# A change to a kernel

A Trainium2 kernel in Tile for eight cores. Each change is traced through the code before it is run; then its result is given, and at the end why.

## The inputs

From the reference program:

~~~python
D_MODEL = 1024
BATCH = 1
SEQ = 1024
DEPTH = 2
GRID_W = 64
HEAD_DIM = 64
BLOCK = 128
A_HEADS = 8
A_KV = 2
B_HEADS = 8
B_KV = 2
WINDOW = 128
C_HEADS = 16
NA_ROWS = 8
NA_COLS = 16
MEM_LEN = 256
M_HEADS = 4
M_HEAD_DIM = 128
MEM_W = M_HEADS * M_HEAD_DIM
REL_BUCKETS = 32
REL_MAX_DIST = 128
ROPE_THETA = 10000.0
EPS = 1e-6
MIX_EVEN = A_HEADS * HEAD_DIM + B_HEADS * HEAD_DIM + MEM_W
MIX_ODD = C_HEADS * HEAD_DIM + MEM_W
SPLIT_EVEN = [A_HEADS * HEAD_DIM, A_KV * HEAD_DIM, A_KV * HEAD_DIM,
              B_HEADS * HEAD_DIM, B_KV * HEAD_DIM, B_KV * HEAD_DIM,
              MEM_W, MIX_EVEN]
SPLIT_ODD = [C_HEADS * HEAD_DIM, C_HEADS * HEAD_DIM, C_HEADS * HEAD_DIM,
             MEM_W, MIX_ODD]
IN_EVEN = sum(SPLIT_EVEN)
IN_ODD = sum(SPLIT_ODD)
N_EVEN = (DEPTH + 1) // 2
N_ODD = DEPTH // 2
kernel_name = "hybrid_grid_encoder_block"
_drawn_inputs = setup_float32
def setup_float32(seed: int = 0) -> dict:
    key = jax.random.key(0)
    ks = jax.random.split(key, 16)
    f32 = jnp.float32
    nrm = lambda k, shp: jax.random.normal(k, shp, dtype=f32)
    return {
        "x": nrm(ks[0], (BATCH, SEQ, D_MODEL)),
        "mem": nrm(ks[1], (BATCH, MEM_LEN, D_MODEL)),
        "norm_gain": 1.0 + 0.05 * nrm(ks[2], (DEPTH, D_MODEL)),
        "mem_norm_gain": 1.0 + 0.05 * nrm(ks[3], (D_MODEL,)),
        "w_in_even": nrm(ks[4], (N_EVEN, D_MODEL, IN_EVEN)) * D_MODEL ** -0.5,
        "w_out_even": nrm(ks[5], (N_EVEN, MIX_EVEN, D_MODEL)) * MIX_EVEN ** -0.5,
        "q_norm_a": 1.0 + 0.05 * nrm(ks[6], (N_EVEN, HEAD_DIM)),
        "k_norm_a": 1.0 + 0.05 * nrm(ks[7], (N_EVEN, HEAD_DIM)),
        "sink_b": 0.5 * nrm(ks[8], (N_EVEN, B_HEADS)),
        "rel_bias": 0.5 * nrm(ks[9], (REL_BUCKETS, B_HEADS)),
        "w_in_odd": nrm(ks[10], (N_ODD, D_MODEL, IN_ODD)) * D_MODEL ** -0.5,
        "w_out_odd": nrm(ks[11], (N_ODD, MIX_ODD, D_MODEL)) * MIX_ODD ** -0.5,
        "rpb_c": 0.5 * nrm(ks[12], (N_ODD, C_HEADS, 2 * NA_ROWS - 1, 2 * NA_COLS - 1)),
        "w_mem_kv": nrm(ks[13], (DEPTH, D_MODEL, 2 * MEM_W)) * D_MODEL ** -0.5,
        "final_norm_gain": 1.0 + 0.05 * nrm(ks[14], (D_MODEL,)),
    }
def setup_float32(seed=0):
    import zlib
    import numpy as np
    out = dict(_drawn_inputs(seed))
    spreads = {}
    factors = {'norm_gain': 5.645,
     'mem_norm_gain': 8.0,
     'q_norm_a': 8.0,
     'k_norm_a': 8.0,
     'sink_b': 8.0,
     'rel_bias': 3.356}
    for name, (base, spread) in spreads.items():
        noise = np.random.default_rng([zlib.crc32(name.encode()), seed]).standard_normal(out[name].shape)
        drawn = base * np.exp(spread * noise) if base else spread * noise
        out[name] = __import__('jax').numpy.asarray(drawn.astype(out[name].dtype))
    for name, factor in factors.items():
        out[name] = (out[name] * factor).astype(out[name].dtype)
    return out
def setup_inputs():
    return {k: jnp.asarray(v).astype(jnp.bfloat16) for k, v in setup_float32(0).items()}
~~~

## The kernel

This version passes the check below. Parts that the changes do not touch are left out, as marked.

~~~python
import numpy as np
from concourse import bass, mybir
BF = mybir.dt.bfloat16
F16 = mybir.dt.float16
F32 = mybir.dt.float32
AF = mybir.ActivationFunctionType
ALU = mybir.AluOpType
AX = mybir.AxisListType
EPS = 1e-6
NEG = -1.0e9
GROUPS = [list(range(8))]
def input_shard_spec():
# ... lines 13 to 39 left out
def _c_mask():
    m = np.zeros((128, 2, 12, 3, 32), np.float32)
    for half in range(2):
        for ty, (strip, c0) in enumerate(((3, 32), (1, 8), (0, 0))):
            for r in range(8):
                for c in range(16):
                    row, col = half * 8 + r, strip * 16 + c
                    rs, cs = min(max(row - 4, 0), 8), min(max(col - 8, 0), 48)
                    kr = half * 4 + np.arange(12)
                    kc = c0 + np.arange(32)
                    ok = ((kr >= rs) & (kr < rs + 8))[:, None] & ((kc >= cs) & (kc < cs + 16))[None]
                    m[127 - (r * 16 + c), half, :, ty] = np.where(ok, 0.0, NEG)
    return m.reshape(128, 2304)
def kernel(tc, ins, outs):
    import ml_dtypes
    nc = tc.nc
    out = outs[0]
    bf = lambda a: np.ascontiguousarray(a).astype(ml_dtypes.bfloat16)
    d_rope = nc.inline_tensor(_rope_table(), name="rope_tab")
    d_oh = nc.inline_tensor(bf(_bucket_onehot()), name="bucket_oh")
    d_cm = nc.inline_tensor(bf(_c_mask()), name="c_mask")
    d_flip = nc.inline_tensor(bf(np.eye(128, dtype=np.float32)[::-1]), name="flip")
    d_id = nc.inline_tensor(np.eye(128, dtype=np.float16), name="ident")
    edge = np.zeros((8, 128, 2), np.float32)
    edge[0, :, 0] = NEG
    edge[7, :, 1] = NEG
    d_edge = nc.inline_tensor(edge.reshape(1024, 2), name="edge_tab")
    pid = nc.partition_id()
    from contextlib import ExitStack
    with ExitStack() as st:
# ... lines 70 to 82 stand in the diff
        def W(shape, dt, name, bufs=None, tag=None):
# ... lines 84 to 94 stand in the diff
            for b in held:
                after(d, b)
            return d
        def after(d, b):
            tc.add_manual_dep(
                d.ins, b.ins.name,
                mybir.DependencyInfo(mybir.DependencyClass.Sync, mybir.DependencyReason.DATA),
                reason="this load gives way to an exchange",
            )
        we = ins["w_in_even"][0].rearrange("(k p) n -> p k n", p=128)
        wo_ = ins["w_in_odd"][0].rearrange("(k p) n -> p k n", p=128)
        xt = T([128, 1024], BF, "xt")
        ld(out=xt[:], in_=ins["x"][0])
        gains = T([1, 4, 1024], BF, "gains")
        ld(out=gains[:, 0:2, :], in_=ins["norm_gain"][:, :].rearrange("(o a) d -> o a d", o=1))
        ident = T([128, 128], F16, "ident")
        ld(out=ident[:], in_=d_id[:])
        wkv = T([128, 8, 512], BF, "wkv")
        ld(out=wkv[:, :, 0:256], in_=we[:, :, 512:768])
        rope = T([128, 128], F32, "rope")
        ld(out=rope[:], in_=d_rope[bass.ds(pid * 128, 128), :])
        gqk = T([128, 2, 64], BF, "gqk")
        ld(out=gqk[:, 1, :], in_=ins["k_norm_a"][0].partition_broadcast(128))
        ld(out=wkv[:, :, 256:512], in_=we[:, :, 1280:1536])
        ld(out=gqk[:, 0, :], in_=ins["q_norm_a"][0].partition_broadcast(128))
        ld(out=gains[:, 2, :], in_=ins["mem_norm_gain"][:].rearrange("(o d) -> o d", o=1))
        ld(out=gains[:, 3, :], in_=ins["final_norm_gain"][:].rearrange("(o d) -> o d", o=1))
        wqa = T([128, 8, 512], BF, "wqa")
        ld(out=wqa[:], in_=we[:, :, 0:512])
        memt = T([128, 2, 1024], BF, "memt")
        ld(out=memt[:], in_=ins["mem"][0].rearrange("(j p) d -> p j d", p=128))
        relb = T([33, 8], BF, "relb")
        nc.vector.memset(relb[32:33, :], 1.0)
        ld(out=relb[0:32, :], in_=ins["rel_bias"][:, :])
        ohb = T([33, 512], BF, "ohb")
        ld(out=ohb[:], in_=d_oh[:])
        wm = T([128, 2, 8, 128], BF, "wm")
        for l in range(2):
            ld(out=wm[:, l], in_=ins["w_mem_kv"][l].rearrange("(k p) n -> p k n", p=128))
        wqb = T([128, 8, 512], BF, "wqb")
        wqm = [T([128, 8, 512], BF, "wqm0")]
        edg = T([128, 2], F32, "edg")
        sinkb = T([128, 8], BF, "sinkb")
        flip = T([128, 128], BF, "flip")
        wg0 = T([128, 3, 8, 512], BF, "wg0")
        wout = [T([128, 12, 1024], BF, "wout0")]
        def load_wg(i):
            ld(out=wg0[:, i], in_=we[:, :, 2048 + 512 * i : 2560 + 512 * i])
        def load_wout(l, order=(0, 1, 2)):
            src = ins["w_out_even" if l == 0 else "w_out_odd"][0].rearrange("(k p) n -> p k n", p=128)
            for i in order:
                ld(out=wout[l][:, 4 * i : 4 * i + 4, :], in_=src[:, 4 * i : 4 * i + 4, :])
        ones = T([1, 128], BF, "ones")
# ... lines 148 to 150 left out
        gb = [T([128, 1024], BF, f"gb{i}") for i in range(4)]
        def bcast_gain(i):
            for n in range(2):
                ps = accp()
                nc.tensor.matmul(ps[:], lhsT=ones[:], rhs=gains[:, i, 512 * n : 512 * n + 512], start=True, stop=True)
                if i == 0:
                    nc.vector.tensor_copy(gb[i][:, 512 * n : 512 * n + 512], ps[:])
                else:
                    nc.scalar.copy(gb[i][:, 512 * n : 512 * n + 512], ps[:])
        cgq, cgk = T([128, 2, 64], F32, "cgq"), T([128, 2, 64], F32, "cgk")
        for dst, gi, sc in ((cgk, 1, 8.0), (cgq, 0, 1.0)):
            nc.vector.scalar_tensor_tensor(
                out=dst[:, 0, :], in0=rope[:, 0:64], scalar=sc, in1=gqk[:, gi, :], op0=ALU.mult, op1=ALU.mult
            )
            for a in range(2):
                v = lambda ap: ap.rearrange("p (h a i) -> p h a i", h=2, a=2)
                nc.vector.scalar_tensor_tensor(
# ... lines 168 to 171 left out
                    op0=ALU.mult,
# ... lines 173 to 179 left out
        def norm_rows(src, gain, dst):
            ss = W([128, 1], F32, "nss")
            junk = W([128, 1024], BF, "njunk", bufs=1)
            nc.scalar.activation(junk[:], src, AF.Square, accum_out=ss[:])
            r = rsqrt_sum(ss[:], 1024, 1)
            for n in range(2):
                c = slice(512 * n, 512 * n + 512)
                nc.vector.scalar_tensor_tensor(
                    out=dst[:, c], in0=src[:, c], scalar=r[:], in1=gain[:, c], op0=ALU.mult, op1=ALU.mult
                )
# ... lines 190 to 203 left out
        def transpose8(src, dst):
            pt = tps()
            for n in range(2):
                for k in range(4 * n, 4 * n + 4):
                    nc.tensor.transpose(pt[:, 128 * k : 128 * k + 128], src[:, 128 * k : 128 * k + 128], ident[:])
                v = pt[:, 512 * n : 512 * n + 512].rearrange("p (k t) -> p k t", k=4)
                (nc.vector.tensor_copy if n == 0 else nc.scalar.copy)(dst[:, 4 * n : 4 * n + 4], v)
        def proj(hT, w):
            ps = accp()
            for k in range(8):
                nc.tensor.matmul(ps[:], lhsT=hT[:, k, :], rhs=w[:, k, :], start=(k == 0), stop=(k == 7))
            return ps
        bcast_gain(0)
        h0 = T([128, 1024], F16, "h0")
        norm_rows(xt[:], gb[0][:], h0[:])
        warm = T([128, 512], BF, "warm")
        nc.gpsimd.memset(warm[:], 0.0)
        pw = accp()
        for i in range(7):
            nc.tensor.matmul(pw[:], lhsT=warm[:, 0:128], rhs=warm[:], start=True, stop=True)
        hT0 = T([128, 8, 128], F16, "hT0")
        transpose8(h0, hT0[:])
        def rope_of(ps, nh, cg, add):
            t1 = W([128, nh, 64], F32, f"t1{nh}", bufs=1)
            t2 = W([128, nh, 64], F32, f"t2{nh}", bufs=1)
            nc.vector.tensor_tensor(
                t1[:], ps.rearrange("p (h d) -> p h d", h=nh), cg[:, 0, :].unsqueeze(1).to_broadcast([128, nh, 64]),
                op=ALU.mult,
            )
            cv = cg[:, 1, :].rearrange("p (f a i) -> p f a i", f=2, a=2)
            for a in range(2):
                nc.vector.tensor_tensor(
                    t2[:].rearrange("p h (f a i) -> p h f a i", f=2, a=2)[:, :, :, a, :],
                    ps.rearrange("p (h f a i) -> p h f a i", h=nh, f=2, a=2)[:, :, :, 1 - a, :],
                    cv[:, :, a, :].unsqueeze(1).to_broadcast([128, nh, 2, 16]),
                    op=ALU.mult,
                )
            add(t1[:], t1[:], t2[:], op=ALU.add)
            return t1
        pay = T([128, 512], F16, "pay")
        kk = T([128, 256], F16, "kk")
        pka = accp()
        for k in range(8):
            nc.tensor.matmul(pka[:, 0:128], lhsT=hT0[:, k, :], rhs=wkv[:, k, 0:128], start=(k == 0), stop=(k == 7))
        sq2 = W([128, 128], F32, "sq2", bufs=1)
        ss2 = W([128, 2], F32, "ss2", bufs=1)
        for h in range(2):
            c = slice(64 * h, 64 * h + 64)
            nc.scalar.activation(sq2[:, c], pka[:, c], AF.Square, accum_out=ss2[:, h : h + 1])
        r = rsqrt_sum(ss2[:], 64, 2)
        t = rope_of(pka[:, 0:128], 2, cgk, nc.vector.tensor_tensor)
        nc.vector.tensor_tensor(
            kk[:, 0:128].rearrange("p (h d) -> p h d", h=2), t[:], r[:].unsqueeze(2).to_broadcast([128, 2, 64]),
            op=ALU.mult,
        )
        ps = accp()
        for k in range(8):
            nc.tensor.matmul(ps[:, 0:384], lhsT=hT0[:, k, :], rhs=wkv[:, k, 128:512], start=(k == 0), stop=(k == 7))
        nc.scalar.copy(kk[:, 128:256], ps[:, 128:256])
        nc.scalar.mul(pay[:, 128:256], ps[:, 0:128], 0.5)
        nc.scalar.mul(pay[:, 384:512], ps[:, 256:384], 0.5)
        pt = tps()
        for j in (1, 0):
            nc.tensor.transpose(pt[:, 128 * j : 128 * j + 128], kk[:, 128 * j : 128 * j + 128], ident[:])
        nc.vector.tensor_copy(
            pay[:].rearrange("p (a b c) -> p a b c", a=2, b=2)[:, :, 0, :], pt[:, 0:256].rearrange("p (a c) -> p a c", a=2)
        )
        every = T([128, 10, 512], F16, "every")
        nc.gpsimd.memset(every[:, 0, 256:512], 0.0)
        nc.gpsimd.memset(every[:, 9, 256:512], 0.0)
        with tc.collective(replica_groups=GROUPS, shared_outs=[every[:, 1:9, :]], sems=1) as cc:
            (recv,) = cc.sems
            inc = cc.remote_dma_broadcast_einops(every[:, 1:9, :], pay[:], remote_sem=recv, repeat="R p f -> S p R f")
            cc.wait_inc(recv, 16, acquire=[every[:, 1:9, :]])
        def headpair_view(t):
            return t[:].rearrange("p (t g d) -> p g t d", t=4, g=2)
        def transpose4(src, dst):
            pt = tps()
            for j in range(4):
                nc.tensor.transpose(pt[:, 128 * j : 128 * j + 128], src[:, 128 * j : 128 * j + 128], ident[:])
            nc.vector.tensor_copy(dst, pt[:, 0:512].rearrange("p (t q) -> p t q", t=4))
        ps = proj(hT0, wqa)
# ... lines 286 to 323 stand in the diff
            nc.vector.scalar_tensor_tensor(out=dst, in0=th[:], scalar=1.0, in1=ps, op0=ALU.add, op1=ALU.mult)
# ... lines 325 to 367 stand in the diff
        ld(out=tdr[:].rearrange("h r c -> (h r) c"), in_=tz[:])
        wgm1 = T([128, 8, 512], BF, "wgm1")
        wqm.append(T([128, 8, 512], BF, "wqm1"))
        ld(out=wqm[1][:], in_=wo_[:, :, 3072:3584])
        ld(out=tdr[:, 4:19, 16:47], in_=ins["rpb_c"][0, bass.ds(pid * 2, 2), :, :])
        ld(out=wgm1[:], in_=wo_[:, :, 4608:5120])
        edr = dr.tile([2, 16, 23, 3, 32], BF, name="edr")
        for h in range(2):
            for y in range(3):
                ld(
                    out=edr[h, :, :, y, :],
                    in_=bass.AP(tdr[:].tensor, h * 23 * 64 + 8 * y, [[1, 16], [64, 23], [1, 32]]),
                )
        wqkvg = T([128, 8, 4, 128], BF, "wqkvg")
        def load_qkvg(j):
            ld(out=wqkvg[:, :, j, :], in_=wo_[:, :, bass.ds(pid * 128 + (0, 1024, 2048, 3584)[j], 128)])
        load_qkvg(1)
        load_qkvg(0)
        wout.append(T([128, 12, 1024], BF, "wout1"))
        cmask = T([128, 2304], BF, "cmask")
        biasC = T([128, 2, 2, 12, 3, 32], BF, "biasC")
        def load_biasC():
            ld(out=cmask[:], in_=d_cm[:])
            for h in range(2):
                for half in range(2):
                    ld(
                        out=biasC[:, h, half].rearrange("p a y b -> p (a y b)"),
                        in_=bass.AP(
                            edr[:].tensor, h * 35328 + (0 if half else 384), [[96, 8], [2208, 16], [1, 1152]]
                        ),
                    )
            for h in range(2):
                bc = biasC[:, h].rearrange("p u a y b -> p (u a y b)")
                nc.gpsimd.tensor_tensor(bc, bc, cmask[:], op=ALU.add)
        def evac_on(eng, dst, src):
            if eng == "v":
                nc.vector.tensor_copy(dst, src)
            else:
                nc.scalar.copy(dst, src)
        def transposes(P, n, engs):
            pt = tps()
            for j in range(n):
                nc.tensor.transpose(pt[:, 128 * j : 128 * j + 128], P(j), ident[:])
            PTs = W([128, 1024], F16, "PTs", bufs=3)
            a = 0
            for e, c in engs:
                evac_on(e, PTs[:, a : a + 128 * c], pt[:, a : a + 128 * c])
                a += 128 * c
            return PTs
        def pv(dst, PTs, j0, n, vchunk):
            for j in range(n):
                nc.tensor.matmul(
                    dst, lhsT=PTs[:, 128 * (j0 + j) : 128 * (j0 + j) + 128], rhs=vchunk(j),
                    start=(j == 0), stop=(j == n - 1),
                )
        def recip(dn, n):
            rd = W([128, n], F32, f"rd{n}", bufs=4)
            nc.vector.reciprocal(rd[:], dn)
            return rd
        def gated(dst, acc, rd, gate):
            nc.vector.scalar_tensor_tensor(out=dst, in0=acc, scalar=rd, in1=gate, op0=ALU.mult, op1=ALU.mult)
        def pair_attention(t, L, score, bias, vchunk, engs):
            S = sps()
            Sv = S[:].rearrange("p (g k) -> p g k", g=2)
            for g in range(2):
                q, k = score(g)
                nc.tensor.matmul(Sv[:, g, 0:L], lhsT=q, rhs=k, start=True, stop=False)
            for g in range(2):
                nc.tensor.matmul(Sv[:, g, 0:L], lhsT=flip[:], rhs=bias(g), start=False, stop=True)
            nm = W([128, 2], F32, "nm2", bufs=4)
            nc.vector.tensor_reduce(nm[:], Sv[:, :, 0:L], axis=AX.X, op=ALU.max, negate=True)
            dn = W([128, 2], F32, "dn2", bufs=4)
            P = W([128, 1024], F16, "P", bufs=3)
            for g in range(2):
                nc.scalar.activation(
                    P[:, 512 * g : 512 * g + L], Sv[:, g, 0:L], AF.Exp, bias=nm[:, g : g + 1], scale=1.0,
                    accum_out=dn[:, g : g + 1],
                )
            PTs = transposes(lambda j: P[:, 512 * (j // 3) + 128 * (j % 3) : 512 * (j // 3) + 128 * (j % 3) + 128], 6, engs)
            acc = accp()
            for g in range(2):
# ... lines 449 to 455 stand in the diff
                    nc.tensor.matmul(
                        SS[g][:, 512 * j : 512 * j + 512],
                        lhsT=qaT[64 * g : 64 * g + 64, t, :],
                        rhs=every[64 * g : 64 * g + 64, 1 + 4 * j : 5 + 4 * j, 0:128],
                        start=True,
                        stop=True,
                    )
            for g in range(2):
                h = 4 * g + t
                nm = W([128, 1], F32, "nm", bufs=4)
                nc.vector.tensor_reduce(nm[:], SS[g][:], axis=AX.X, op=ALU.max, negate=True)
                dn = W([128, 1], F32, "dn", bufs=4)
                P = W([128, 1024], F16, "P", bufs=3)
                nc.scalar.activation(P[:], SS[g][:], AF.Exp, bias=nm[:], scale=1.0, accum_out=dn[:])
                PTs = transposes(lambda j: P[:, 128 * j : 128 * j + 128], 8, (("v", 4), ("s", 4)))
                acc = accp()
# ... lines 472 to 493 stand in the diff
            for j in range(2):
                for h in range(4):
                    nc.tensor.transpose(
                        pt[:, 512 * j + 128 * h : 512 * j + 128 * h + 128],
                        mall[:, 4 + h, 256 * l + 128 * j : 256 * l + 128 * j + 128],
                        ident[:],
                    )
            nc.scalar.mul(mvs[l][:].rearrange("p j c -> p (j c)"), pt[:], 0.5)
        def mem_attention(qmT, l, gate, y, yoff):
            S = sps()
            for h in range(4):
                nc.tensor.matmul(
                    S[:, 256 * h : 256 * h + 256], lhsT=qmT[:, h, :], rhs=mall[:, h, 256 * l : 256 * l + 256],
                    start=True, stop=True,
                )
            nm = W([128, 4], F32, "nm4")
            nc.vector.tensor_reduce(nm[:], S[:].rearrange("p (h k) -> p h k", h=4), axis=AX.X, op=ALU.max, negate=True)
            dn = W([128, 4], F32, "dn4")
            P = W([128, 1024], F16, "P", bufs=3)
            for h in range(4):
                nc.scalar.activation(
                    P[:, 256 * h : 256 * h + 256], S[:, 256 * h : 256 * h + 256], AF.Exp, bias=nm[:, h : h + 1],
                    scale=1.0, accum_out=dn[:, h : h + 1],
                )
            PTs = transposes(lambda j: P[:, 128 * j : 128 * j + 128], 8, (("v", 4), ("v", 4)))
            acc = accp()
            for h in range(4):
                pv(acc[:, 128 * h : 128 * h + 128], PTs, 2 * h, 2, lambda j: mvs[l][:, j, 128 * h : 128 * h + 128])
            rd = recip(dn[:], 4)
# ... lines 523 to 544 stand in the diff
        transpose8(h1, hT1[:])
        hall = T([128, 8, 8, 128], F16, "hall")
        with tc.collective(replica_groups=GROUPS, shared_outs=[hall[:]], sems=1) as cc:
            (recv,) = cc.sems
            cc.remote_dma_broadcast_einops(
                hall[:].rearrange("p r k t -> p r (k t)"), hT1[:].rearrange("p k t -> p (k t)"),
                remote_sem=recv, repeat="R p f -> S p R f",
            )
            cc.wait_inc(recv, 16, acquire=[hall[:]])
        qmT1 = mem_queries(hT1, 1)
        gsm = T([128, 512], F16, "gsm")
        ps = proj(hT1, wgm1)
        gate_of(ps[:], gsm[:])
        ym = T([128, 512], F16, "ym")
        mem_attention(qmT1, 1, gsm, ym, 0)
        yTm = T([128, 4, 128], F16, "yTm")
        transpose4(ym, yTm[:])
        load_qkvg(2)
        load_qkvg(3)
        load_biasC()
        qTc = T([128, 2, 4, 128], F16, "qTc")
        kTc = T([128, 1024], F16, "kTc")
        gTc = T([128, 1024], F16, "gTc")
        def projT(j, half):
            ps = accp()
            for k in range(8):
                nc.tensor.matmul(
                    ps[:], lhsT=wqkvg[:, k, j, :], rhs=hall[:, 4 * half : 4 * half + 4, k, :],
                    start=(k == 0), stop=(k == 7),
                )
            return ps
        for half in range(2):
            ps = projT(1, half)
            hold = nc.scalar.copy(kTc[:, 512 * half : 512 * half + 512], ps[:])
        def do_q(half):
# ... lines 580 to 586 stand in the diff
        c0s = (0, 8, 24, 32)
        vs = T([128, 4, 4, 128], F16, "vs")
        vT = T([128, 4, 512], F16, "vT")
        for half in range(2):
            ps = projT(2, half)
            pvw = ps[:].rearrange("p (r c) -> p r c", c=64)
            for s in range(4):
                dst = vT[:, s, 256 * half : 256 * half + 256].rearrange("p (r c) -> p r c", c=32)
                if s % 2:
                    nc.scalar.mul(dst, pvw[:, :, c0s[s] : c0s[s] + 32], 0.5)
                else:
                    nc.vector.tensor_scalar(dst, pvw[:, :, c0s[s] : c0s[s] + 32], 0.5, None, op0=ALU.mult)
        for s2 in range(2):
            pt = tps()
            for j in range(8):
# ... lines 602 to 607 stand in the diff
        held.clear()
# ... lines 609 to 646 stand in the diff
            cc.remote_dma_broadcast_einops(
                yTr[:], yTc[:].rearrange("p (s t) -> p s t", s=8), remote_sem=recv, rearrange="R p S f -> S p R f"
            )
            cc.wait_inc(recv, 16, acquire=[yTr[:]])
        x2 = T([128, 1024], F32, "x2")
        for n in range(2):
            ps = accp()
            for i in range(12):
                k = (8, 9, 10, 11, 0, 1, 2, 3, 4, 5, 6, 7)[i]
                lh = yTm[:, k - 8, :] if k >= 8 else yTr[:, k, :]
                nc.tensor.matmul(
                    ps[:], lhsT=lh, rhs=wout[1][:, k, 512 * n : 512 * n + 512], start=(i == 0), stop=(i == 11)
                )
            nc.vector.tensor_tensor(x2[:, 512 * n : 512 * n + 512], ps[:], x1[:, 512 * n : 512 * n + 512], op=ALU.add)
        ob = T([128, 1024], BF, "ob")
        norm_halves(x2[:], gb[3][:], ob[:])
        oall = T([128, 8, 1024], BF, "oall")
        with tc.collective(replica_groups=GROUPS, shared_outs=[oall[:]], sems=1) as cc:
            (recv,) = cc.sems
            cc.remote_dma_broadcast_einops(oall[:], ob[:], remote_sem=recv, repeat="R p f -> S p R f")
            cc.wait_inc(recv, 16, acquire=[oall[:]])
        nc.sync.dma_start(out=out[0].rearrange("(r p) d -> p r d", p=128), in_=oall[:])
~~~

## The check

Each version is built for the chip and then run in the instruction-level simulator with its race detector on. The run must end, and the outputs must be finite and agree with the reference within bounds. A version can fail by a data race, a semaphore race, a deadlock, NaN or inf, wrong values, a read of memory that it has not written, or a refusal by the build. The simulator fills memory that was never written with NaN and refuses most reads of bytes that still belong to an earlier tile. Tile gives a tile its slot at its first write; tiles of one tag take their slots in the order in which the code first writes them, while other ready work may be reordered; a deadlock over slots is found when the kernel is built.

## Change 1, to the kernel above

~~~diff
--- before.py
+++ after.py
@@ -70,13 +70,12 @@
         cp = st.enter_context(tc.sbuf_pool(name="const", bufs=1))
         wk = st.enter_context(tc.sbuf_pool(name="work", bufs=2))
         pS = st.enter_context(tc.psum_pool(name="pS", bufs=2))
-        pT = st.enter_context(tc.psum_pool(name="pT", bufs=2))
-        pA = st.enter_context(tc.psum_pool(name="pA", bufs=2))
+        pG = st.enter_context(tc.psum_pool(name="pG", bufs=4))
         dr = st.enter_context(tc.tile_pool(name="dram", bufs=1, space=bass.MemoryType.DRAM))
         shared = {
             "wqkvg": "wkv", "wgm1": "wqa", "wqm1": "wqb", "wout1": "wg0", "hall": "wout0", "oall": "wout0",
             "gains": "mall", "x1": "memT", "x2": "memn", "vT": "biasB", "vs": "memt", "qTc": "h0", "kTc": "hT0",
-            "gTc": "xt", "yTc": "h1", "yTr": "hT1", "ob": "h0", "yT0": "cmask",
+            "gTc": "xt", "sbr": "every", "yTc": "h1", "yTr": "hT1", "ob": "h0", "yT0": "cmask",
         }
         def T(shape, dt, name):
             return cp.tile(shape, dt, name=name, tag=shared.get(name, name))
@@ -84,11 +83,11 @@
             kw = {} if bufs is None else {"bufs": bufs}
             return wk.tile(shape, dt, name=name, tag=tag or name, **kw)
         def accp():
-            return pA.tile([128, 512], F32, name="acc", tag="acc")
+            return pG.tile([128, 512], F32, name="acc", tag="G")
         def sps():
             return pS.tile([128, 1024], F32, name="S", tag="S")
         def tps():
-            return pT.tile([128, 1024], F16, name="PT", tag="PT")
+            return pG.tile([128, 1024], F16, name="PT", tag="G")
         held = []
         def ld(**kw):
             d = nc.sync.dma_start(**kw)
@@ -286,38 +285,35 @@
         qa = T([128, 512], F16, "qa")
         sq8 = W([128, 8, 64], F32, "sq8", bufs=1, tag="th")
         nc.scalar.activation(sq8[:].rearrange("p h d -> p (h d)"), ps[:], AF.Square)
-        t = rope_of(ps[:], 8, cgq, nc.gpsimd.tensor_tensor)
         ss8 = W([128, 8], F32, "ss8", bufs=1)
         hold = nc.vector.reduce_sum(ss8[:], sq8[:], axis=AX.X)
         r = rsqrt_sum(ss8[:], 64, 8)
+        t = rope_of(ps[:], 8, cgq, nc.vector.tensor_tensor)
         nc.vector.tensor_tensor(
             headpair_view(qa), t[:].rearrange("p (g t) d -> p g t d", g=2),
             r[:].rearrange("p (g t) -> p g t", g=2).unsqueeze(3).to_broadcast([128, 2, 4, 64]), op=ALU.mult,
         )
         qaT = T([128, 4, 128], F16, "qaT")
         transpose4(qa, qaT[:])
+        gs0 = T([128, 1536], F16, "gs0")
+        ps = accp()
+        nc.tensor.matmul(ps[0:8, :], lhsT=relb[:], rhs=ohb[:], start=True, stop=True)
+        fb = T([8, 512], BF, "fb")
+        nc.vector.tensor_copy(fb[:], ps[0:8, :])
+        fbd = dr.tile([8, 512], BF, name="fbd")
+        biasB = T([128, 8, 385], BF, "biasB")
+        ld(out=fbd[:], in_=fb[:])
         held.append(hold)
         load_wg(0)
         ld(out=wqb[:], in_=we[:, :, 768:1280])
-        held.clear()
-        bcast_gain(2)
-        gs0 = T([128, 1536], F16, "gs0")
-        memn = T([128, 2, 1024], F16, "memn")
-        memT = T([128, 8, 256], F16, "memT")
-        for j in range(2):
-            norm_rows(memt[:, j, :], gb[2][:], memn[:, j, :])
-            transpose8(memn[:, j, :], memT[:, :, 128 * j : 128 * j + 128])
-        mpay = T([128, 512], F16, "mpay")
-        for l in range(2):
-            ps = accp()
-            for k in range(8):
-                nc.tensor.matmul(ps[:, 0:256], lhsT=wm[:, l, k, :], rhs=memT[:, k, :], start=(k == 0), stop=(k == 7))
-            nc.scalar.copy(mpay[:, 256 * l : 256 * l + 256], ps[:, 0:256])
-        mall = T([128, 8, 512], F16, "mall")
-        with tc.collective(replica_groups=GROUPS, shared_outs=[mall[:]], sems=1) as cc:
-            (recv,) = cc.sems
-            cc.remote_dma_broadcast_einops(mall[:], mpay[:], remote_sem=recv, repeat="R p f -> S p R f")
-            cc.wait_inc(recv, 16, acquire=[mall[:]])
+        ld(out=biasB[:, :, 0:384], in_=bass.AP(fbd[:].tensor, 0, [[1, 128], [512, 8], [1, 384]]))
+        ld(out=edg[:], in_=d_edge[bass.ds(pid * 128, 128), :])
+        ld(out=sinkb[:], in_=ins["sink_b"][0].partition_broadcast(128))
+        ld(out=flip[:], in_=d_flip[:])
+        load_wg(2)
+        ld(out=wqm[0][:], in_=we[:, :, 1536:2048])
+        load_wg(1)
+        load_wout(0)
         def gate_of(ps, dst):
             th = W([128, 512], F32, "th", bufs=1)
             nc.scalar.activation(th[:], ps, AF.Tanh, scale=0.5)
@@ -325,43 +321,6 @@
         def gate0(i):
             ps = proj(hT0, wg0[:, i])
             gate_of(ps[:], gs0[:, 512 * i : 512 * i + 512])
-        gate0(0)
-        load_wg(1)
-        ps = accp()
-        nc.tensor.matmul(ps[0:8, :], lhsT=relb[:], rhs=ohb[:], start=True, stop=True)
-        fb = T([8, 512], BF, "fb")
-        nc.vector.tensor_copy(fb[:], ps[0:8, :])
-        fbd = dr.tile([8, 512], BF, name="fbd")
-        ld(out=fbd[:], in_=fb[:])
-        biasB = T([128, 8, 385], BF, "biasB")
-        ld(out=biasB[:, :, 0:384], in_=bass.AP(fbd[:].tensor, 0, [[1, 128], [512, 8], [1, 384]]))
-        ld(out=wqm[0][:], in_=we[:, :, 1536:2048])
-        ld(out=edg[:], in_=d_edge[bass.ds(pid * 128, 128), :])
-        ld(out=flip[:], in_=d_flip[:])
-        ld(out=sinkb[:], in_=ins["sink_b"][0].partition_broadcast(128))
-        load_wg(2)
-        load_wout(0)
-        nc.gpsimd.tensor_copy(biasB[:, :, 384], sinkb[:])
-        nc.vector.tensor_scalar_add(biasB[:, :, 0:128], biasB[:, :, 0:128], edg[:, 0:1])
-        nc.vector.tensor_scalar_add(biasB[:, :, 256:384], biasB[:, :, 256:384], edg[:, 1:2])
-        ps = proj(hT0, wqb)
-        q_ps = ps
-        qb = T([128, 512], F16, "qb")
-        nc.scalar.mul(headpair_view(qb), ps[:].rearrange("p (g t d) -> p g t d", g=2, t=4), 0.125)
-        qbT = T([128, 4, 128], F16, "qbT")
-        transpose4(qb, qbT[:])
-        def mem_queries(hT, l):
-            ps = proj(hT, wqm[l])
-            qm = W([128, 512], F16, "qm")
-            nc.scalar.mul(qm[:], ps[:], 128.0**-0.5)
-            qmT = W([128, 4, 128], F16, "qmT")
-            transpose4(qm, qmT[:])
-            return qmT
-        bcast_gain(1)
-        bcast_gain(3)
-        qmT0 = mem_queries(hT0, 0)
-        gate0(1)
-        gate0(2)
         tz = T([46, 64], BF, "tz")
         nc.gpsimd.memset(tz[:], 0.0)
         tdr = dr.tile([2, 23, 64], BF, name="tdr")
@@ -449,7 +408,7 @@
                 pv(acc[:, 64 * g : 64 * g + 64], PTs, 3 * g, 3, lambda j: vchunk(g, j))
             return acc, recip(dn[:], 2)
         y0 = T([128, 1536], F16, "y0")
-        for t in range(4):
+        def attention_a(t):
             SS = [sps(), sps()]
             for j in range(2):
                 for g in range(2):
@@ -472,22 +431,48 @@
                 pv(acc[:, 0:64], PTs, 0, 8, lambda j: every[:, 1 + j, 128 + 64 * g : 192 + 64 * g])
                 rd = recip(dn[:], 1)
                 gated(y0[:, 64 * h : 64 * h + 64], acc[:, 0:64], rd[:], gs0[:, 64 * h : 64 * h + 64])
-        kwin = T([128, 385], F16, "kwin")
-        vwin = T([128, 3, 128], F16, "vwin")
-        nc.vector.memset(kwin[:, 384:385], 0.0)
-        nc.gpsimd.tensor_copy(kwin[:, 0:384].rearrange("p (a b) -> p a b", a=3), every[:, bass.ds(pid, 3), 256:384])
-        nc.gpsimd.tensor_copy(vwin[:], every[:, bass.ds(pid, 3), 384:512])
-        for t in range(4):
-            acc, rd = pair_attention(
-                t, 385,
-                lambda g: (qbT[64 * g : 64 * g + 64, t, :], kwin[64 * g : 64 * g + 64, :]),
-                lambda g: biasB[:, 4 * g + t, :],
-                lambda g, j: vwin[:, j, 64 * g : 64 * g + 64],
-                (("v", 3), ("s", 3)),
-            )
-            for g in range(2):
-                o = 512 + 64 * (4 * g + t)
-                gated(y0[:, o : o + 64], acc[:, 64 * g : 64 * g + 64], rd[:, g : g + 1], gs0[:, o : o + 64])
+        attention_a(0)
+        gate0(0)
+        bcast_gain(2)
+        bcast_gain(1)
+        bcast_gain(3)
+        memn = T([128, 2, 1024], F16, "memn")
+        memT = T([128, 8, 256], F16, "memT")
+        for j in range(2):
+            norm_rows(memt[:, j, :], gb[2][:], memn[:, j, :])
+            transpose8(memn[:, j, :], memT[:, :, 128 * j : 128 * j + 128])
+        mpay = T([128, 512], F16, "mpay")
+        for l in range(2):
+            ps = accp()
+            for k in range(8):
+                nc.tensor.matmul(ps[:, 0:256], lhsT=wm[:, l, k, :], rhs=memT[:, k, :], start=(k == 0), stop=(k == 7))
+            nc.scalar.copy(mpay[:, 256 * l : 256 * l + 256], ps[:, 0:256])
+        mall = T([128, 8, 512], F16, "mall")
+        with tc.collective(replica_groups=GROUPS, shared_outs=[mall[:]], sems=1) as cc:
+            (recv,) = cc.sems
+            cc.remote_dma_broadcast_einops(mall[:], mpay[:], remote_sem=recv, repeat="R p f -> S p R f")
+            cc.wait_inc(recv, 16, acquire=[mall[:]])
+        attention_a(1)
+        ps = proj(hT0, wqb)
+        q_ps = ps
+        qb = T([128, 512], F16, "qb")
+        nc.scalar.mul(headpair_view(qb), ps[:].rearrange("p (g t d) -> p g t d", g=2, t=4), 0.125)
+        qbT = T([128, 4, 128], F16, "qbT")
+        transpose4(qb, qbT[:])
+        attention_a(2)
+        def mem_queries(hT, l):
+            ps = proj(hT, wqm[l])
+            qm = W([128, 512], F16, "qm")
+            nc.scalar.mul(qm[:], ps[:], 128.0**-0.5)
+            qmT = W([128, 4, 128], F16, "qmT")
+            transpose4(qm, qmT[:])
+            return qmT
+        qmT0 = mem_queries(hT0, 0)
+        gate0(2)
+        attention_a(3)
+        nc.gpsimd.tensor_copy(biasB[:, :, 384], sinkb[:])
+        nc.vector.tensor_scalar_add(biasB[:, :, 0:128], biasB[:, :, 0:128], edg[:, 0:1])
+        nc.vector.tensor_scalar_add(biasB[:, :, 256:384], biasB[:, :, 256:384], edg[:, 1:2])
         mvs = [T([128, 2, 512], F16, "mv0"), T([128, 2, 512], F16, "mv1")]
         for l in range(2):
             pt = tps()
@@ -523,22 +508,40 @@
             for h in range(4):
                 o = 128 * h
                 gated(y[:, yoff + o : yoff + o + 128], acc[:, o : o + 128], rd[:, h : h + 1], gate[:, o : o + 128])
+        mem_attention(qmT0, 0, gs0[:, 1024:1536], y0, 1024)
+        gate0(1)
         yT0 = T([128, 12, 128], F16, "yT0")
-        for i in range(2):
-            transpose4(y0[:, 512 * i : 512 * i + 512], yT0[:, 4 * i : 4 * i + 4, :])
-        po = sps()
-        for n in range(2):
-            c = slice(512 * n, 512 * n + 512)
-            for k in range(8):
-                nc.tensor.matmul(po[:, c], lhsT=yT0[:, k, :], rhs=wout[0][:, k, c], start=(k == 0), stop=False)
-        mem_attention(qmT0, 0, gs0[:, 1024:1536], y0, 1024)
+        x1 = T([128, 1024], F32, "x1")
+        def out_piece(src, ks):
+            for n in range(2):
+                c = slice(512 * n, 512 * n + 512)
+                ps = accp()
+                for i, k in enumerate(ks):
+                    nc.tensor.matmul(
+                        ps[:], lhsT=yT0[:, k, :], rhs=wout[0][:, k, c], start=(i == 0), stop=(i == len(ks) - 1)
+                    )
+                nc.vector.tensor_tensor(x1[:, c], ps[:], src[:, c], op=ALU.add)
+        transpose4(y0[:, 0:512], yT0[:, 0:4, :])
         transpose4(y0[:, 1024:1536], yT0[:, 8:12, :])
-        x1 = T([128, 1024], F32, "x1")
-        for n in range(2):
-            c = slice(512 * n, 512 * n + 512)
-            for k in range(8, 12):
-                nc.tensor.matmul(po[:, c], lhsT=yT0[:, k, :], rhs=wout[0][:, k, c], start=False, stop=(k == 11))
-            nc.vector.tensor_tensor(x1[:, c], po[:, c], xt[:, c], op=ALU.add)
+        kwin = T([128, 385], F16, "kwin")
+        vwin = T([128, 3, 128], F16, "vwin")
+        nc.vector.memset(kwin[:, 384:385], 0.0)
+        nc.gpsimd.tensor_copy(kwin[:, 0:384].rearrange("p (a b) -> p a b", a=3), every[:, bass.ds(pid, 3), 256:384])
+        nc.gpsimd.tensor_copy(vwin[:], every[:, bass.ds(pid, 3), 384:512])
+        for t in range(4):
+            acc, rd = pair_attention(
+                t, 385,
+                lambda g: (qbT[64 * g : 64 * g + 64, t, :], kwin[64 * g : 64 * g + 64, :]),
+                lambda g: biasB[:, 4 * g + t, :],
+                lambda g, j: vwin[:, j, 64 * g : 64 * g + 64],
+                (("v", 3), ("s", 3)),
+            )
+            for g in range(2):
+                o = 512 + 64 * (4 * g + t)
+                gated(y0[:, o : o + 64], acc[:, 64 * g : 64 * g + 64], rd[:, g : g + 1], gs0[:, o : o + 64])
+        out_piece(xt, (0, 1, 2, 3, 8, 9, 10, 11))
+        transpose4(y0[:, 512:1024], yT0[:, 4:8, :])
+        out_piece(x1, (4, 5, 6, 7))
         h1 = T([128, 1024], F16, "h1")
         norm_halves(x1[:], gb[1][:], h1[:])
         hT1 = T([128, 8, 128], F16, "hT1")
@@ -580,7 +583,7 @@
             ps = projT(0, half)
             nc.scalar.mul(
                 qTc[:, half].rearrange("p s (r c) -> p r s c", c=16),
-                ps[:].rearrange("p (r s c) -> p r s c", r=8, s=4),
+                ps[:].rearrange("p (r s c) -> p r s c", r=8, s=4)[:, ::-1, :, ::-1],
                 0.125,
             )
         do_q(0)
@@ -602,6 +605,61 @@
                 s, rc = 2 * s2 + j // 4, j % 4
                 nc.tensor.transpose(pt[:, 128 * j : 128 * j + 128], vT[:, s, 128 * rc : 128 * rc + 128], ident[:])
             nc.vector.tensor_copy(vs[:, 2 * s2 : 2 * s2 + 2].rearrange("p s r c -> p (s r c)"), pt[:])
+        yTc = T([128, 1024], F16, "yTc")
+        sbr = T([128, 3, 2, 384], F32, "sbr")
+        def attention_c(half, s):
+            S = sps()
+            sb = sbr[:, (4 * half + s) % 3]
+            nm = W([128, 2], F32, "nm2", bufs=4)
+            dn = W([128, 2], F32, "dn2", bufs=4)
+            P = W([128, 1024], F16, "P", bufs=3)
+            for h in range(2):
+                nc.tensor.matmul(
+                    S[:, 512 * h : 512 * h + 384],
+                    lhsT=qTc[64 * h : 64 * h + 64, half, s, :],
+                    rhs=kTc[64 * h : 64 * h + 64, 256 * half : 256 * half + 768].rearrange(
+                        "p (r c) -> p r c", c=64
+                    )[:, :, c0s[s] : c0s[s] + 32],
+                    start=True, stop=True,
+                )
+            for h in range(2):
+                nc.vector.tensor_tensor_reduce(
+                    out=sb[:, h].rearrange("p (a b) -> p a b", a=12),
+                    in0=S[:, 512 * h : 512 * h + 384].rearrange("p (a b) -> p a b", a=12),
+                    in1=biasC[:, h, half, :, (2, 1, 1, 0)[s], :],
+                    op0=ALU.add, op1=ALU.min, scale=-1.0, scalar=3.0e38, accum_out=nm[:, h : h + 1],
+                )
+                nc.scalar.activation(
+                    P[:, 384 * h : 384 * h + 384], sb[:, h], AF.Exp, bias=nm[:, h : h + 1], scale=-1.0,
+                    accum_out=dn[:, h : h + 1],
+                )
+            PTs = transposes(lambda j: P[:, 128 * j : 128 * j + 128], 6, (("s", 6),) if s % 2 else (("v", 6),))
+            acc = accp()
+            for h in range(2):
+                pv(acc[:, 64 * h : 64 * h + 64], PTs, 3 * h, 3, lambda j: vs[:, s, half + j, 64 * h : 64 * h + 64])
+            rd = recip(dn[:], 2)
+            nc.vector.tensor_tensor(
+                yts[half][:, s].rearrange("p (g d) -> p g d", g=2),
+                acc[:, 0:128].rearrange("p (g d) -> p g d", g=2),
+                rd[:].unsqueeze(2).to_broadcast([128, 2, 64]),
+                op=ALU.mult,
+            )
+        def finish_c(half):
+            pt = tps()
+            for s in range(4):
+                nc.tensor.transpose(pt[:, 128 * s : 128 * s + 128], yts[half][:, s, :], ident[:])
+            vw = lambda ap: ap[:, 512 * half : 512 * half + 512].rearrange("p (r s c) -> p s r c", r=8, s=4)
+            for s2 in range(2):
+                c = slice(2 * s2, 2 * s2 + 2)
+                nc.vector.tensor_tensor(
+                    vw(yTc[:])[:, c],
+                    pt[:, 0:512].rearrange("p (s r c) -> p s r c", s=4, r=8)[:, c, ::-1, ::-1],
+                    vw(gTc[:])[:, c],
+                    op=ALU.mult,
+                )
+        yts = [W([128, 4, 128], F16, "yt"), W([128, 4, 128], F16, "yt")]
+        for s in range(4):
+            attention_c(0, s)
         do_q(1)
         held.append(hold)
         load_wout(1, (2, 0, 1))
@@ -609,38 +667,11 @@
         for half in range(2):
             ps = projT(3, half)
             gate_of(ps[:], gTc[:, 512 * half : 512 * half + 512])
-        yTc = T([128, 1024], F16, "yTc")
-        for half in range(2):
-            yt = W([128, 4, 128], F16, "yt")
-            for s in range(4):
-                acc, rd = pair_attention(
-                    s, 384,
-                    lambda h: (
-                        qTc[64 * h : 64 * h + 64, half, s, :],
-                        kTc[64 * h : 64 * h + 64, 256 * half : 256 * half + 768].rearrange(
-                            "p (r c) -> p r c", c=64
-                        )[:, :, c0s[s] : c0s[s] + 32],
-                    ),
-                    lambda h: biasC[:, h, half, :, (2, 1, 1, 0)[s], :],
-                    lambda h, j: vs[:, s, half + j, 64 * h : 64 * h + 64],
-                    (("s", 6),) if s % 4 else (("v", 6),),
-                )
-                nc.vector.tensor_tensor(
-                    yt[:, s].rearrange("p (g d) -> p g d", g=2),
-                    acc[:, 0:128].rearrange("p (g d) -> p g d", g=2),
-                    rd[:].unsqueeze(2).to_broadcast([128, 2, 64]),
-                    op=ALU.mult,
-                )
-            pt = tps()
-            for s in range(4):
-                nc.tensor.transpose(pt[:, 128 * s : 128 * s + 128], yt[:, s, :], ident[:])
-            vw = lambda ap: ap[:, 512 * half : 512 * half + 512].rearrange("p (r s c) -> p s r c", r=8, s=4)
-            for s2 in range(2):
-                c = slice(2 * s2, 2 * s2 + 2)
-                nc.vector.tensor_tensor(
-                    vw(yTc[:])[:, c], pt[:, 0:512].rearrange("p (s r c) -> p s r c", s=4, r=8)[:, c], vw(gTc[:])[:, c],
-                    op=ALU.mult,
-                )
+        for s in range(4):
+            attention_c(1, s)
+            if s == 1:
+                finish_c(0)
+        finish_c(1)
         yTr = T([128, 8, 128], F16, "yTr")
         with tc.collective(replica_groups=GROUPS, shared_outs=[yTr[:]], sems=1) as cc:
             (recv,) = cc.sems
~~~

### Trace

1. Hunks in order.
   - Pools: `pT` and `pA` become `pG` with 4 slots and one tag "G". `sbr` joins tag "every".
   - `accp` and `tps` both draw from "G".
   - After `proj(hT0, wqa)`: the rope add moves from gpsimd to vector. `gs0`, `fb`, `fbd` and `biasB` move up. `held.clear()` goes and the loads are reordered. The memory-norm and `mall` block leaves.
   - `gate0(0)`, the bias work, `qb`, `mem_queries`, `bcast_gain(1)`, `bcast_gain(3)`, `gate0(1)` and `gate0(2)` leave their old place.
   - The attention A loop becomes `attention_a(t)`, and most of the moved blocks are placed between its four calls.
   - `mem_attention`, `gate0(1)`, the window attention and `out_piece` are reordered. The accumulator `po` is replaced by sums in `x1`.
   - `qTc` is read reversed from PSUM.
   - `attention_c` and `finish_c` replace the `pair_attention` use in the odd layer.

2. PSUM space. `pS` holds two tiles of 1024 fp32, 4096 bytes, so 2 banks each and 4 banks in all. `pG` holds four slots of 2048 bytes, 4 banks. The total is 8, and the Trainium skill's PSUM page gives 8 banks of 2 KiB per partition. It fits exactly.

3. Slots of "G". Can a tile wait for a later one of the same tag? First trips: the two `bcast_gain(0)` tiles, `pw`, then the tile of `transpose8(h0, ...)`. Each is freed by its own copy, or by its matmul for `pw`. A middle trip: in `attention_a`, a PT tile is freed by two evacuations and then `acc` is freed by `gated`. In the last use, `finish_c`, `pt` is freed by two products. Each tile's readers need only earlier tiles, so no cycle appears.

4. `sbr` against `every`. `sbr` is 3·2·384·4 = 9216 bytes and `every` is 10·512·2 = 10240. The last readers of `every` are the `kwin` and `vwin` copies, and the first write to `sbr` comes in `attention_c(0, 0)`, far later. Its ring index `(4 * half + s) % 3` runs 0, 1, 2, 0, then 1, 2, 0, 1 for half 1. These are ordinary accesses to one tile, which Tile orders.

5. `held`. `held.append(hold)` now precedes many loads, with no clear until the one after `load_wout(1, (2, 0, 1))`. Each such load depends on `hold = nc.vector.reduce_sum(ss8[:], ...)`. That needs `sq8`, `ps`, `hT0` and `wqa`, all loaded before the append. `ld(out=fbd[:], in_=fb[:])` stands before the append. No load is needed by its own hold, so this closes.

6. Bias loads. `biasB[:, :, 0:384]` reads `fbd` up to element 127 + 7·512 + 383 = 4094 of 4096. `fbd` is written from `fb` earlier in the code. Column 384 comes from `sinkb` before the window attention. In bounds and written.

7. `attention_a(0)`, the first call. Its reads include `qaT` (written by `transpose4(qa, qaT[:])`), `every` (received and zeroed earlier), and the gate in `gated(y0[:, 64 * h : 64 * h + 64], acc[:, 0:64], rd[:], gs0[:, 64 * h : 64 * h + 64])`. Who writes `gs0[:, 0:512]` before that? With t = 0 and h = 4 * g + t, the gate columns are 0:64 for g = 0 and 256:320 for g = 1.

8. Writers of `gs0`. The new `gs0 = T([128, 1536], F16, "gs0")` only names the tile. The only writer is `gate_of(ps[:], gs0[:, 512 * i : 512 * i + 512])` inside `gate0(i)`. The old call `gate0(0)` stood right after that definition, and the diff removes it. The new calls are `gate0(0)` after `attention_a(0)`, `gate0(2)` after `attention_a(2)`, and `gate0(1)` after `mem_attention`. The printed code between the definition and `attention_a(0)` covers `tz`, `tdr`, `edr`, the weight loads, the helper functions and `y0`. None of it calls `gate0` or writes `gs0`. The tag "gs0" is shared with nothing, so no earlier tile supplies those bytes either.

9. Could scheduling put `gate0(0)` ahead of the read? Dependencies follow the order in which code is traced. At the `gated` instruction there is no earlier writer, so no read-after-write edge arises. The later `gate0(0)` writes become writes after the read and must wait for it. The read therefore precedes every write on every schedule. The tile does not even hold a slot by a first write at that point. This is a read of memory never written. Calls t = 1, 2 and 3 read columns of 0:512 after `gate0(0)`, so only t = 0 is affected.

10. The other gates. `mem_attention(qmT0, 0, gs0[:, 1024:1536], ...)` follows `gate0(2)`. The window loop reads `gs0[:, 512:1024]` after `gate0(1)`. Both are sound.

11. `gains` and `mall` share a tag. `bcast_gain(2)`, `(1)` and `(3)` now all come before the `mall` collective, so `gains` has been read by the time its slot passes on.

12. `out_piece`. The first call covers k = 0..3 and 8..11, written by the two `transpose4` calls above it. It writes `x1` = product + `xt`. The second adds k = 4..7 in place after the third `transpose4`. Twelve chunks, each used once, with a start and stop per group.

13. Odd layer. The mask is stored at row `127 - (r * 16 + c)`. Reversing r and c on the `qTc` read puts query 127 − p at position p, which matches `biasC` without the flip. `finish_c` reverses r and c again before multiplying by `gTc`. In `tensor_tensor_reduce`, read as sum, scale −1, then minimum from 3.0e38, `nm` is minus the maximum, and `Exp` with scale −1 restores the sign. Only `S` is in PSUM, so the one-PSUM-input limit on a VectorE instruction in the Trainium skill's PSUM page is kept. The skill does not state the builder's rules for this call or for reversed slices. `gTc` is complete before `finish_c(0)`.

14. Weighing. Pools, tags, bias and the reversed order hold up on the printed lines. The fault in steps 7 to 9 is certain on every schedule and comes early in the even layer: `attention_a(0)` uses `gs0` before `gate0(0)` has produced it. A refusal or NaN would be another face of the same unwritten read. The forecast is a failure by a read of memory never written.

Verdict before the run: it reads memory that it has not written, or goes out of bounds (chance of passing: 3 in 100).

### Result

The version read memory that it had not written, or went out of bounds.

~~~text
concourse.bass_interp.WorkerFailure: Worker process crashed during simulation: 1 (exit code 1), 2 (exit code 1), 3 (exit code 1), 4 (exit code 1), 5 (exit code 1), 6 (exit code 1), 7 (exit code 1), 8 (exit code 1)
Worker 1 raised RuntimeError: Attempt to read data for sbuf tensor gs0_283 (id: 53) accessed memory that's uninitialized
(The other workers' errors are in this exception's `raised`, and on stderr.)
~~~

## Trying a fix

Steps 7 to 9 found this fault. The message's `gs0_283` (id 53) is the tile `gs0`, and the refused read is the gate operand of `gated` in `attention_a(0)`. `gate0(0)` must stand before that call; the other gates already precede their readers.

~~~diff
--- before.py
+++ after.py
@@ -432,6 +432,6 @@
                 rd = recip(dn[:], 1)
                 gated(y0[:, 64 * h : 64 * h + 64], acc[:, 0:64], rd[:], gs0[:, 64 * h : 64 * h + 64])
+        gate0(0)
         attention_a(0)
-        gate0(0)
         bcast_gain(2)
         bcast_gain(1)
~~~

`gate0(0)` writes columns 0:512, so every `gated` read in the four attention A calls gets a written gate. Its inputs `hT0` and `wg0[:, 0]` are loaded earlier, and its `acc` and `th` tiles free themselves, so no space is added. The build already accepted the other reordering. What remains is a fault the early stop hid, most likely in `tensor_tensor_reduce`, the reversed slices or the `sbr` reuse of `every`; passing is likely. Chance of passing: 85 in 100.

The patched version passed the check.

The run confirms that one swap of two calls lets the simulated program finish within the check; the patched version was not run on a chip. The patch cures the fault. It gives up tracing `attention_a(0)` ahead of the first gate, and every other part of the change stays. The forecast says that "`hT0` and `wg0[:, 0]` are loaded earlier"; `hT0` is not loaded but written by `transpose8(h0, hT0[:])`. No other place needs mending.

## Why change 1 failed

The deciding rule is the code's own order: dependencies follow the traced accesses, so a write traced after a read waits for that read and cannot supply it. Before the change, `gate0(0)` stood right after the definition of `gate0`, ahead of the attention loop, and that protected the read.

A chip would be harmed (not run): heads 0 and 4 of `y0` would be multiplied by leftover SBUF bytes, and nothing rewrites those columns with the right gate.

The trace in hindsight. Steps 7 to 9 decided it, and the runs bear them out.

Step 3 is false in "In the last use, `finish_c`, `pt` is freed": the last tiles of tag "G" are the two `accp()` tiles of the `x2` loop, one for each n, each freed by its addition into `x2`. No cycle follows from that either.

Step 5 is false in "`sq8`, `ps`, `hT0` and `wqa`, all loaded before the append": only `wqa` is loaded, and the other three are computed on chip. All four are written by code that stands before the append, so its conclusion holds.

The patched version settles, for the simulator, the doubts about the reversed slices and `tensor_tensor_reduce` that step 13 examined. No second fault showed.

To carry over. When a change turns a loop into a function and interleaves its calls with moved producer blocks, check for the first call that each operand slice it reads was already written earlier in code order; a tile named earlier is not a tile written.
